# S5 scan loop: first quarter of each chunk's input products issued during the previous chunk's scan, with the tensor and vector loops split to match

A Trainium2 kernel in raw Bass, reviewed for correctness before it was run.

## The reference

~~~python
import math
import jax
import jax.numpy as jnp
from jax import lax
import numpy as np
D_MODEL = 2048
BATCH = 1
SEQ = 256
DEPTH = 1
S5_GROUP_CH = 16
S5_STATE = 64
S5_WIDTH = D_MODEL
S5_GROUPS = S5_WIDTH // S5_GROUP_CH
DT_MIN = 1e-3
DT_MAX = 1e-1
DN_QK_HEADS = 16
DN_V_HEADS = 32
DN_HEAD_DIM = 128
DN_KEY_WIDTH = DN_QK_HEADS * DN_HEAD_DIM
DN_VALUE_WIDTH = DN_V_HEADS * DN_HEAD_DIM
DN_CONV_CH = 2 * DN_KEY_WIDTH + DN_VALUE_WIDTH
DN_CONV = 4
DN_CHUNK = 64
N_EXPERTS = 32
TOP_K = 4
D_EXPERT = 512
SWIGLU_LIMIT = 7.0
SWIGLU_ALPHA = 1.702
MOE_BLOCK = 128
DEEPNORM_ALPHA = (2 * DEPTH) ** 0.25
DEEPNORM_BETA = (8 * DEPTH) ** -0.25
LN_EPS = 1e-5
RMS_EPS = 1e-6
L2_EPS = 1e-6
S5_MAX_REAL = -1e-4
OFF_S5 = 0
OFF_QKV = OFF_S5 + S5_WIDTH
OFF_Z = OFF_QKV + DN_CONV_CH
OFF_BETA = OFF_Z + DN_VALUE_WIDTH
OFF_DECAY = OFF_BETA + DN_V_HEADS
OFF_GATE_S5 = OFF_DECAY + DN_V_HEADS
OFF_GATE_DN = OFF_GATE_S5 + D_MODEL
IN_COLS = OFF_GATE_DN + D_MODEL
kernel_name = 'hybrid_s5_gdn_moe_deepnorm'
def layer_norm(x, g, b):
    xf = x.astype(jnp.float32)
    mu = jnp.mean(xf, axis=-1, keepdims=True)
    var = jnp.mean(jnp.square(xf - mu), axis=-1, keepdims=True)
    y = (xf - mu) * lax.rsqrt(var + LN_EPS) * g.astype(jnp.float32) + b.astype(jnp.float32)
    return y.astype(x.dtype)
def l2_normalize(t):
    return t * lax.rsqrt(jnp.sum(jnp.square(t), axis=-1, keepdims=True) + L2_EPS)
def causal_depthwise_conv(x, w):
    T = x.shape[1]
    K = w.shape[1]
    xp = jnp.pad(x, ((0, 0), (K - 1, 0), (0, 0)))
    out = xp[:, 0:T, :] * w[:, 0]
    for j in range(1, K):
        out = out + xp[:, j:j + T, :] * w[:, j]
    return out
def s5_branch(u, lam_re, lam_im, log_dt, b_re, b_im, c_re, c_im, d_skip, w_glu_a, w_glu_b):
    f32 = jnp.float32
    bsz, T, _ = u.shape
    u = u.astype(f32).reshape(bsz, T, S5_GROUPS, S5_GROUP_CH)
    lre = jnp.minimum(lam_re.astype(f32), S5_MAX_REAL)
    lim = lam_im.astype(f32)
    dt = jnp.exp(log_dt.astype(f32))[:, None]
    mag = jnp.exp(lre * dt)
    a_re = mag * jnp.cos(lim * dt)
    a_im = mag * jnp.sin(lim * dt)
    den = jnp.square(lre) + jnp.square(lim)
    f_re = ((a_re - 1.0) * lre + a_im * lim) / den
    f_im = (a_im * lre - (a_re - 1.0) * lim) / den
    br = b_re.astype(f32)
    bi = b_im.astype(f32)
    bb_re = f_re[..., None] * br - f_im[..., None] * bi
    bb_im = f_re[..., None] * bi + f_im[..., None] * br
    bu_re = jnp.einsum('btgp,gnp->btgn', u, bb_re)
    bu_im = jnp.einsum('btgp,gnp->btgn', u, bb_im)
    lam_bar_re = jnp.broadcast_to(a_re, bu_re.shape)
    lam_bar_im = jnp.broadcast_to(a_im, bu_im.shape)
    def combine(earlier, later):
        ar1, ai1, br1, bi1 = earlier
        ar2, ai2, br2, bi2 = later
        return (ar2 * ar1 - ai2 * ai1,
                ar2 * ai1 + ai2 * ar1,
                ar2 * br1 - ai2 * bi1 + br2,
                ar2 * bi1 + ai2 * br1 + bi2)
    _, _, s_re, s_im = lax.associative_scan(
        combine, (lam_bar_re, lam_bar_im, bu_re, bu_im), axis=1)
    y = (jnp.einsum('btgn,gpn->btgp', s_re, c_re.astype(f32))
         - jnp.einsum('btgn,gpn->btgp', s_im, c_im.astype(f32))
         + d_skip.astype(f32) * u)
    y = jax.nn.gelu(y.reshape(bsz, T, S5_WIDTH))
    return (y @ w_glu_a.astype(f32)) * jax.nn.sigmoid(y @ w_glu_b.astype(f32))
def chunked_gated_delta_rule(q, k, v, g, beta):
    bsz, T, H, dk = q.shape
    dv = v.shape[-1]
    C = DN_CHUNK
    n = T // C
    q = q * (dk ** -0.5)
    def to_chunks(t):
        return t.reshape(bsz, n, C, H, -1).transpose(0, 3, 1, 2, 4)
    q, k, v = to_chunks(q), to_chunks(k), to_chunks(v)
    g = g.reshape(bsz, n, C, H).transpose(0, 3, 1, 2)
    beta = beta.reshape(bsz, n, C, H).transpose(0, 3, 1, 2)
    g = jnp.cumsum(g, axis=-1)
    incl = jnp.tril(jnp.ones((C, C), dtype=bool))
    strict = jnp.tril(jnp.ones((C, C), dtype=bool), -1)
    decay = jnp.exp(jnp.where(incl, g[..., :, None] - g[..., None, :], -jnp.inf))
    kb = k * beta[..., None]
    a_mat = jnp.where(strict, jnp.einsum('bhncd,bhnsd->bhncs', kb, k) * decay, 0.0)
    lower = a_mat + jnp.eye(C, dtype=a_mat.dtype)
    rhs = jnp.concatenate([v * beta[..., None], kb * jnp.exp(g)[..., None]], axis=-1)
    sol = lax.linalg.triangular_solve(lower, rhs, left_side=True, lower=True, unit_diagonal=True)
    u_chunk = sol[..., :dv]
    w_chunk = sol[..., dv:]
    attn_intra = jnp.where(incl, jnp.einsum('bhncd,bhnsd->bhncs', q, k) * decay, 0.0)
    q_dec = q * jnp.exp(g)[..., None]
    k_dec = k * jnp.exp(g[..., -1:] - g)[..., None]
    g_last = jnp.exp(g[..., -1])
    def step(S, xs):
        qd, wc, uc, at, kd, gl = xs
        v_new = uc - jnp.einsum('bhcd,bhde->bhce', wc, S)
        o = jnp.einsum('bhcd,bhde->bhce', qd, S) + jnp.einsum('bhcs,bhse->bhce', at, v_new)
        S = S * gl[..., None, None] + jnp.einsum('bhcd,bhce->bhde', kd, v_new)
        return S, o
    xs = (jnp.moveaxis(q_dec, 2, 0), jnp.moveaxis(w_chunk, 2, 0), jnp.moveaxis(u_chunk, 2, 0),
          jnp.moveaxis(attn_intra, 2, 0), jnp.moveaxis(k_dec, 2, 0), jnp.moveaxis(g_last, 2, 0))
    S0 = jnp.zeros((bsz, H, dk, dv), jnp.float32)
    _, o = lax.scan(step, S0, xs)
    return o.transpose(1, 0, 3, 2, 4).reshape(bsz, T, H, dv)
def deltanet_branch(qkv, z, beta_logit, decay_logit, conv_w, a_log, dt_bias, norm_w, w_dn_out):
    f32 = jnp.float32
    bsz, T, _ = qkv.shape
    qkv = jax.nn.silu(causal_depthwise_conv(qkv.astype(f32), conv_w.astype(f32)))
    q = l2_normalize(qkv[..., :DN_KEY_WIDTH].reshape(bsz, T, DN_QK_HEADS, DN_HEAD_DIM))
    k = l2_normalize(qkv[..., DN_KEY_WIDTH:2 * DN_KEY_WIDTH].reshape(bsz, T, DN_QK_HEADS, DN_HEAD_DIM))
    v = qkv[..., 2 * DN_KEY_WIDTH:].reshape(bsz, T, DN_V_HEADS, DN_HEAD_DIM)
    rep = DN_V_HEADS // DN_QK_HEADS
    q = jnp.repeat(q, rep, axis=2)
    k = jnp.repeat(k, rep, axis=2)
    beta = jax.nn.sigmoid(beta_logit.astype(f32))
    g = -jnp.exp(a_log.astype(f32)) * jax.nn.softplus(decay_logit.astype(f32) + dt_bias.astype(f32))
    o = chunked_gated_delta_rule(q, k, v, g, beta)
    o = o * lax.rsqrt(jnp.mean(jnp.square(o), axis=-1, keepdims=True) + RMS_EPS)
    o = o * norm_w.astype(f32) * jax.nn.silu(z.astype(f32).reshape(bsz, T, DN_V_HEADS, DN_HEAD_DIM))
    return o.reshape(bsz, T, DN_VALUE_WIDTH) @ w_dn_out.astype(f32)
def token_mixer(x, w_in, dn_conv_w, dn_a_log, dn_dt_bias, dn_norm_w, w_dn_out,
                s5_lam_re, s5_lam_im, s5_log_dt, s5_b_re, s5_b_im, s5_c_re, s5_c_im, s5_d,
                w_glu_a, w_glu_b, w_mix_out):
    proj = x @ w_in
    y_s5 = s5_branch(proj[..., OFF_S5:OFF_QKV], s5_lam_re, s5_lam_im, s5_log_dt,
                     s5_b_re, s5_b_im, s5_c_re, s5_c_im, s5_d, w_glu_a, w_glu_b)
    y_dn = deltanet_branch(proj[..., OFF_QKV:OFF_Z], proj[..., OFF_Z:OFF_BETA],
                           proj[..., OFF_BETA:OFF_DECAY], proj[..., OFF_DECAY:OFF_GATE_S5],
                           dn_conv_w, dn_a_log, dn_dt_bias, dn_norm_w, w_dn_out)
    gate_s5 = jax.nn.sigmoid(proj[..., OFF_GATE_S5:OFF_GATE_DN].astype(jnp.float32))
    gate_dn = jax.nn.sigmoid(proj[..., OFF_GATE_DN:IN_COLS].astype(jnp.float32))
    merged = gate_s5 * y_s5 + gate_dn * y_dn
    return (merged @ w_mix_out.astype(jnp.float32)).astype(x.dtype)
def routed_experts(x, w_router, b_router, w_gate, b_gate, w_up, b_up, w_down, b_down):
    bsz, T_seq, D = x.shape
    T = bsz * T_seq
    x2 = x.reshape(T, D)
    logits = x2.astype(jnp.float32) @ w_router.astype(jnp.float32) + b_router.astype(jnp.float32)
    top_val, top_idx = lax.top_k(logits, TOP_K)
    top_w = jax.nn.softmax(top_val, axis=-1)
    TK = T * TOP_K
    flat_e = top_idx.reshape(-1)
    flat_tok = jnp.repeat(jnp.arange(T, dtype=jnp.int32), TOP_K)
    flat_w = top_w.reshape(-1)
    order = jnp.argsort(flat_e)
    se, stok, sw = flat_e[order], flat_tok[order], flat_w[order]
    counts = jnp.bincount(flat_e, length=N_EXPERTS)
    padded = (counts + MOE_BLOCK - 1) // MOE_BLOCK * MOE_BLOCK
    start = jnp.cumsum(counts) - counts
    pend = jnp.cumsum(padded)
    pstart = pend - padded
    dest = pstart[se] + (jnp.arange(TK, dtype=jnp.int32) - start[se])
    n_blocks = -(-TK // MOE_BLOCK) + N_EXPERTS
    n_slots = n_blocks * MOE_BLOCK
    slot_tok = jnp.full((n_slots,), T, jnp.int32).at[dest].set(stok)
    slot_w = jnp.zeros((n_slots,), jnp.float32).at[dest].set(sw)
    block_e = jnp.minimum(jnp.searchsorted(pend, jnp.arange(n_blocks, dtype=jnp.int32) * MOE_BLOCK,
                                           side='right'), N_EXPERTS - 1)
    x_pad = jnp.concatenate([x2, jnp.zeros((1, D), x2.dtype)], axis=0)
    def expert_block(args):
        tok, e = args
        xb = x_pad[tok]
        gate = jnp.minimum(xb @ w_gate[e] + b_gate[e], SWIGLU_LIMIT)
        up = jnp.clip(xb @ w_up[e] + b_up[e], -SWIGLU_LIMIT, SWIGLU_LIMIT)
        h = gate * jax.nn.sigmoid(SWIGLU_ALPHA * gate) * (up + 1.0)
        return h @ w_down[e] + b_down[e]
    y = lax.map(expert_block, (slot_tok.reshape(n_blocks, MOE_BLOCK), block_e))
    y = y.reshape(n_slots, D) * slot_w[:, None]
    out = jax.ops.segment_sum(y, slot_tok, num_segments=T + 1)[:T]
    return out.reshape(bsz, T_seq, D).astype(x.dtype)
def setup_inputs(seed: int = 0) -> dict:
    key = jax.random.key(seed)
    ks = jax.random.split(key, 32)
    f32 = jnp.float32
    L, D = DEPTH, D_MODEL
    def normal(k, shape, scale):
        return jax.random.normal(k, shape, f32) * scale
    def uniform(k, shape, lo, hi):
        return jax.random.uniform(k, shape, f32, lo, hi)
    x = normal(ks[0], (BATCH, SEQ, D), 1.0)
    w_in = normal(ks[1], (L, D, IN_COLS), D ** -0.5)
    dn_conv_w = normal(ks[2], (L, DN_CONV_CH, DN_CONV), DN_CONV ** -0.5)
    dn_a_log = jnp.log(uniform(ks[3], (L, DN_V_HEADS), 1.0, 16.0))
    dn_dt = jnp.exp(uniform(ks[4], (L, DN_V_HEADS), math.log(DT_MIN), math.log(DT_MAX)))
    dn_dt_bias = dn_dt + jnp.log(-jnp.expm1(-dn_dt))
    dn_norm_w = 1.0 + normal(ks[5], (L, DN_HEAD_DIM), 0.02)
    w_dn_out = normal(ks[6], (L, DN_VALUE_WIDTH, D), DN_VALUE_WIDTH ** -0.5)
    s5_lam_re = -0.5 + normal(ks[7], (L, S5_GROUPS, S5_STATE), 0.01)
    s5_lam_im = math.pi * jnp.arange(S5_STATE, dtype=f32) + normal(ks[8], (L, S5_GROUPS, S5_STATE), 0.01)
    s5_log_dt = uniform(ks[9], (L, S5_GROUPS), math.log(DT_MIN), math.log(DT_MAX))
    s5_b_re = normal(ks[10], (L, S5_GROUPS, S5_STATE, S5_GROUP_CH), (2 * S5_GROUP_CH) ** -0.5)
    s5_b_im = normal(ks[11], (L, S5_GROUPS, S5_STATE, S5_GROUP_CH), (2 * S5_GROUP_CH) ** -0.5)
    s5_c_re = normal(ks[12], (L, S5_GROUPS, S5_GROUP_CH, S5_STATE), S5_STATE ** -0.5)
    s5_c_im = normal(ks[13], (L, S5_GROUPS, S5_GROUP_CH, S5_STATE), S5_STATE ** -0.5)
    s5_d = normal(ks[14], (L, S5_GROUPS, S5_GROUP_CH), 1.0)
    w_glu_a = normal(ks[15], (L, S5_WIDTH, D), S5_WIDTH ** -0.5)
    w_glu_b = normal(ks[16], (L, S5_WIDTH, D), S5_WIDTH ** -0.5)
    w_mix_out = normal(ks[17], (L, D, D), D ** -0.5 * DEEPNORM_BETA)
    ln1_g = 1.0 + normal(ks[18], (L, D), 0.02)
    ln1_b = normal(ks[19], (L, D), 0.02)
    w_router = normal(ks[20], (L, D, N_EXPERTS), D ** -0.5)
    b_router = normal(ks[21], (L, N_EXPERTS), 0.01)
    w_gate = normal(ks[22], (L, N_EXPERTS, D, D_EXPERT), D ** -0.5)
    b_gate = normal(ks[23], (L, N_EXPERTS, D_EXPERT), 0.02)
    w_up = normal(ks[24], (L, N_EXPERTS, D, D_EXPERT), D ** -0.5)
    b_up = normal(ks[25], (L, N_EXPERTS, D_EXPERT), 0.02)
    w_down = normal(ks[26], (L, N_EXPERTS, D_EXPERT, D), D_EXPERT ** -0.5 * DEEPNORM_BETA)
    b_down = normal(ks[27], (L, N_EXPERTS, D), 0.02)
    ln2_g = 1.0 + normal(ks[28], (L, D), 0.02)
    ln2_b = normal(ks[29], (L, D), 0.02)
    return {'x': x, 'w_in': w_in, 'dn_conv_w': dn_conv_w, 'dn_a_log': dn_a_log,
            'dn_dt_bias': dn_dt_bias, 'dn_norm_w': dn_norm_w, 'w_dn_out': w_dn_out,
            's5_lam_re': s5_lam_re, 's5_lam_im': s5_lam_im, 's5_log_dt': s5_log_dt,
            's5_b_re': s5_b_re, 's5_b_im': s5_b_im, 's5_c_re': s5_c_re, 's5_c_im': s5_c_im,
            's5_d': s5_d, 'w_glu_a': w_glu_a, 'w_glu_b': w_glu_b, 'w_mix_out': w_mix_out,
            'ln1_g': ln1_g, 'ln1_b': ln1_b, 'w_router': w_router, 'b_router': b_router,
            'w_gate': w_gate, 'b_gate': b_gate, 'w_up': w_up, 'b_up': b_up,
            'w_down': w_down, 'b_down': b_down, 'ln2_g': ln2_g, 'ln2_b': ln2_b}
def reference(x, w_in, dn_conv_w, dn_a_log, dn_dt_bias, dn_norm_w, w_dn_out,
              s5_lam_re, s5_lam_im, s5_log_dt, s5_b_re, s5_b_im, s5_c_re, s5_c_im, s5_d,
              w_glu_a, w_glu_b, w_mix_out, ln1_g, ln1_b, w_router, b_router,
              w_gate, b_gate, w_up, b_up, w_down, b_down, ln2_g, ln2_b):
    h = x
    for l in range(DEPTH):
        mix = token_mixer(h, w_in[l], dn_conv_w[l], dn_a_log[l], dn_dt_bias[l], dn_norm_w[l], w_dn_out[l],
                          s5_lam_re[l], s5_lam_im[l], s5_log_dt[l], s5_b_re[l], s5_b_im[l],
                          s5_c_re[l], s5_c_im[l], s5_d[l], w_glu_a[l], w_glu_b[l], w_mix_out[l])
        h = layer_norm(DEEPNORM_ALPHA * h + mix, ln1_g[l], ln1_b[l])
        ffn = routed_experts(h, w_router[l], b_router[l], w_gate[l], b_gate[l], w_up[l], b_up[l],
                             w_down[l], b_down[l])
        h = layer_norm(DEEPNORM_ALPHA * h + ffn, ln2_g[l], ln2_b[l])
    return h
_drawn_inputs = setup_inputs
def setup_inputs(seed=0):
    import zlib
    import numpy as np
    out = dict(_drawn_inputs(seed))
    spreads = {}
    factors = {'dn_norm_w': 5.195,
     's5_lam_re': 64.0,
     's5_lam_im': 17.291,
     's5_log_dt': 19.44,
     's5_b_re': 36.12,
     's5_b_im': 27.488,
     's5_c_re': 33.072,
     's5_c_im': 26.808,
     'b_router': 3.842,
     'b_gate': 8.0,
     'b_up': 8.0,
     'b_down': 6.417,
     'ln2_g': 7.476,
     'ln2_b': 7.796}
    for name, (base, spread) in spreads.items():
        noise = np.random.default_rng([zlib.crc32(name.encode()), seed]).standard_normal(out[name].shape)
        drawn = base * np.exp(spread * noise) if base else spread * noise
        out[name] = jnp.asarray(drawn.astype(out[name].dtype))
    for name, factor in factors.items():
        out[name] = (out[name] * factor).astype(out[name].dtype)
    return out
~~~

## The kernel before

This version passed the check below.

Parts that the change does not touch are left out, as marked.

~~~python
import math
from contextlib import ExitStack
import concourse.bass as bass
from concourse import mybir
ALU = mybir.AluOpType
ACT = mybir.ActivationFunctionType
F32 = mybir.dt.float32
I32 = mybir.dt.int32
AX_X = mybir.AxisListType.X
P = 128
T = 256
MT = T // P
D = 2048
KD = D // P
SC = 256
RING = 3
H_V, H_QK = 32, 16
GROUPS = 8
GV, GQ = H_V // GROUPS, H_QK // GROUPS
LEVELS = 7
OFF_Q = 2048
OFF_K = OFF_Q + H_QK * P
OFF_V = OFF_K + H_QK * P
OFF_Z = OFF_V + H_V * P
OFF_BD = OFF_Z + H_V * P
OFF_GS5 = OFF_BD + 2 * H_V
OFF_GDN = OFF_GS5 + D
STEPS = 64
NCH = T // STEPS
NJ = 64
N_E, TOP_K, F_E = 32, 4, 512
KF = F_E // P
ALPHA = 2.0 ** 0.25
CAP = 64
LIMIT, SW_ALPHA = 7.0, 1.702
LN_EPS, RMS_EPS, L2_EPS = 1e-5, 1e-6, 1e-6
TWO_PI = 2.0 * math.pi
TWO_PI_HI = 6.28125
TWO_PI_LO = TWO_PI - TWO_PI_HI
PI_SAFE = 3.1415925
S_GROUP = 0
S_U = S_GROUP + 6 * GROUPS
S_DN = S_U + 8
S_GLU = S_DN + 24
S_MIX = S_GLU + 24
U_USE = 2 * GROUPS
DN_USE = U_USE + 3
GLU_USE = DN_USE + 8
GS5_USE = U_USE + 2
MIX_USE = (GLU_USE + 8, GLU_USE + 8, GS5_USE + 8)
def build(nc, x, w_in, conv_w, a_log, dt_bias, norm_w, w_dn, lam_re, lam_im, log_dt, b_re, b_im, c_re, c_im,
# ... lines 52 to 54 left out
    with ExitStack() as ctx:
        def sb(name, shape, dt=F32):
            return ctx.enter_context(nc.sbuf_tensor(name, shape, dt))
        def sem(name):
            return ctx.enter_context(nc.semaphore(name))
        ps = [ctx.enter_context(nc.psum_tensor(f"bank{i}", [P, 512], F32)) for i in range(8)]
# ... lines 61 to 64 left out
        level_mask = masks[:, P:8 * P].rearrange("p (l t) -> p l t", l=LEVELS)
        uch = masks[:, :].rearrange("p (k t) -> p k t", k=KD)
        cw = sb("cw", [P, 64, 4])
        small = sb("small", [P, 448])
# ... lines 69 to 85 left out
        ARENA = 51000
# ... lines 87 to 99 left out
        XT = 12288
        xT = at(XT, KD, T)
        OT = 16384
        oT = at(OT, H_V, T)
        SH = 24576
# ... lines 105 to 117 left out
        R = at(SH + 7936, GV, P)
# ... lines 119 to 132 left out
        SS = at(SS0, STEPS + 1, 2, NJ)
        BT0 = SS0 + (STEPS + 1) * 2 * NJ
        BT = at(BT0, 2, KD, P)
        CT = at(BT0 + 4096, 2, KD, P)
        MG = BT0 + 8192
        mg = at(MG, KD, T)
        TM = MG + 4096
# ... lines 140 to 143 left out
        gdt = at(TM + 512, 512)
        ytmp = at(TM + 1024, 8, STEPS)
        spar = at(MG, 3, P)
        coef = at(MG + 384, 16, NJ)
# ... lines 148 to 159 left out
        GW = at(SH + 8192, KD, F_E)
        UW = at(SH + 16384, KD, F_E)
        DW = at(OT, KF, D)
# ... lines 163 to 211 left out
        s5_loaded, s5_tr, s5_trc, s5_step = sem("s5_loaded"), sem("s5_tr"), sem("s5_trc"), sem("s5_step")
        uch_ready = sem("uch_ready")
        bu_ready, bu_taken, chunk_filled, scan_done = (sem("bu_ready"), sem("bu_taken"), sem("chunk_filled"),
                                                       sem("scan_done"))
        y_ready, y_taken, gd_ready, merged_ready = sem("y_ready"), sem("y_taken"), sem("gd_ready"), sem("merged_ready")
        gelu_done = sem("gelu_done")
        glu_ready, glu_used = sem("glu_ready"), sem("glu_used")
# ... lines 219 to 243 left out
        def _(sp):
# ... lines 245 to 250 left out
            def load_slot(buf, src, bank, taken):
                sp.wait_ge(bank_taken[bank], taken)
                sp.sem_inc(load_free, 1)
                sp.dma_start(ring[:, buf], src).then_inc(slot_loaded[buf], 16)
            with sp.Fori(0, GROUPS) as g:
                for r, col in enumerate((OFF_Q + 256 * g, OFF_K + 256 * g, OFF_V + 512 * g, OFF_V + 256 + 512 * g,
                                         OFF_Z + 512 * g, OFF_Z + 256 + 512 * g)):
# ... lines 258 to 266 left out
            for c, cc in enumerate((c_re, c_im)):
                sp.dma_start(craw[:, c], cc.rearrange("(k a) q n -> (a q) k n", k=KD)).then_inc(s5_loaded, 16)
            sp.dma_start(dsk, d_skip.rearrange("(k a) q -> (a q) k", k=KD), allow_slow_non_contiguous=True).then_inc(s5_loaded, 16)
            with sp.Fori(0, 2) as q:
                for r in range(3):
                    load_slot((S_U + r) % RING, in_rows(w_in[:, ds(768 * q + 256 * r, SC)]), r, U_USE + q + 1)
            for r in range(6, 8):
                load_slot((S_U + r) % RING, in_rows(w_in[:, SC * r:SC * r + SC]), r % 3, U_USE + 3)
            with sp.Fori(0, 8) as c:
                load_slot(S_DN % RING, in_rows(w_in[:, ds(OFF_GDN + SC * c, SC)]), 0, DN_USE + 1 + c)
                for h in range(2):
                    load_slot((S_DN + 1 + h) % RING, tile_rows(w_dn[h * D:h * D + D, ds(SC * c, SC)]), 1,
                              DN_USE + 1 + c)
            with sp.Fori(0, 8) as c:
                load_slot(S_GLU % RING, tile_rows(w_glu_a[:, ds(SC * c, SC)]), 0, GLU_USE + 1 + c)
                load_slot((S_GLU + 1) % RING, tile_rows(w_glu_b[:, ds(SC * c, SC)]), 1, GLU_USE + 1 + c)
# ... lines 283 to 288 left out
            for r in range(1, 2):
                load_slot((S_MIX + r) % RING, tile_rows(w_mix[:, SC * r:SC * r + SC]), r, MIX_USE[r] + 1)
            with sp.Fori(0, 2) as q:
                for r in range(2, 5):
                    load_slot((S_MIX + r) % RING, tile_rows(w_mix[:, ds(768 * q + SC * r, SC)]), r % 3,
# ... lines 294 to 316 left out
            with sp.If(over < 1):
                with sp.Fori(0, N_E - 1) as e:
                    sp.wait_ge(gate_done, e + 1)
                    sp.sem_inc(load_free, 1)
# ... lines 321 to 329 left out
            with sp.If(over > 0):
                with sp.Fori(0, N_E - 1) as e:
                    sp.wait_ge(gate_done, e + 1)
                    sp.sem_inc(load_free, 1)
# ... lines 334 to 347 left out
        def _(pool):
# ... lines 349 to 384 left out
            g.tensor_scalar(halfmask[:, 0:1], halfmask[:, 1:2], -1.0, 1.0, ALU.mult, ALU.add).then_inc(const_ready, 1)
            with pool.Fori(0, GROUPS) as gi:
                for c in range(2):
                    if c == 0:
# ... lines 389 to 417 left out
            g.iota(rt[:, 4], pattern=[[0, MT], [-1, N_E]], base=N_E, channel_multiplier=0,
                   allow_small_or_imprecise_dtypes=True)
            g.iota(slots1, pattern=[[1, CAP]], base=1, channel_multiplier=0, allow_small_or_imprecise_dtypes=True)
            g.memset(upper, 1.0)
            pool.drain()
# ... lines 423 to 427 left out
        def _(pe):
# ... lines 429 to 443 left out
            gl2 = small[:, 128:192]
            mm(ps[0][:, 0:64], upper, gl2, start=True, stop=True)
            mm(ps[0][:, 64:96], ones[:, :], glog[:, 0], start=True, stop=True).then_inc(gcum_ready, 1)
            pe.wait_ge(prologue_done, 1)
            def project(arrived, buf, bank, use, rhs):
                part(arrived, buf, bank, use, rhs, 0, 2 * KD)
            def part(arrived, buf, bank, use, rhs, lo, hi):
# ... lines 451 to 457 left out
                if hi == 2 * KD:
                    last.then_inc(bank_ready[bank], 1)
            with pe.Fori(0, GROUPS) as g:
                for r in range(3):
                    project(16 * (2 * g + 1), r, r, 2 * g, xT)
                pe.wait_ge(sq_ready, g + 1)
                for i in range(2):
                    last = mm(ps[3 + i][:, :], ones[:, :], sq[:, i * 512:i * 512 + 512], start=True, stop=True)
                last.then_inc(ss_ready, 1)
                part(16 * (2 * g + 2), 0, 0, 2 * g + 1, xT, 0, 18)
# ... lines 468 to 471 left out
                def decay_products(c):
                    pe.wait_ge(gu_ready, 2 * g + c + 1)
                    mm(ps[3 + 2 * c][:, :], ones[:, :], gU[:, c].rearrange("p a t -> p (a t)"),
                       start=True, stop=True).then_inc(gb_ready, 1)
                    for i in range(2):
                        for b in range(GQ):
                            last = mm(ps[4 + 2 * c][:, (2 * i + b) * P:(2 * i + b) * P + P],
                                      qkT[:, 1, b, c * P:c * P + P], qkT[:, 1 - i, b, c * P:c * P + P],
                                      start=True, stop=True)
                    last.then_inc(kq_ready, 1)
                def z0(lo, hi):
# ... lines 483 to 495 left out
                for lv in range(LEVELS):
                    for c in range(2):
                        pe.wait_ge(t_ready[c], 8 * g + lv + 1)
                        for a in range(GV):
                            last = mm(ps[3 + 2 * c][:, a * P:a * P + P], At[:, c, a], Ti[:, c, a],
                                      start=True, stop=True)
                        last.then_inc(p_ready[c], 1)
                    z0(16 + 2 * lv, 18 + 2 * lv)
                    for c in range(2):
                        pe.wait_ge(pm_ready[c], 7 * g + lv + 1)
                        for a in range(GV):
                            mm(ps[3 + 2 * c][:, a * P:a * P + P], Tt[:, c, a], Pm[:, c, a], start=True, stop=True)
                        for a in range(GV):
                            last = mm(ps[4 + 2 * c][:, a * P:a * P + P], Pm[:, c, a], Tt[:, c, a],
                                      start=True, stop=True)
                        last.then_inc(x_ready[c], 1)
                    if lv == LEVELS - 1:
# ... lines 513 to 518 left out
                for a in range(GV):
                    last = mm(ps[3][:, a * P:a * P + P], Tt[:, 0, a], vtok[:, 0, a], start=True, stop=True)
                last.then_inc(apply_pe, 1)
                z1(6, 10)
                pe.wait_ge(apply_dve, 3 * g + 1)
                pe.wait_ge(aux_ready, g + 1)
                for a in range(GV):
                    last = mm(ps[4][:, a * P:a * P + P], kdec[:, a], vn[:, 0, a], start=True, stop=True)
                last.then_inc(apply_pe, 1)
                for a in range(GV):
                    last = mm(ps[7][:, a * P:a * P + P], vn[:, 0, a], attn[:, 0, a], start=True, stop=True)
                last.then_inc(apply_pe, 1)
                z1(10, 13)
                pe.wait_ge(apply_act, 3 * g + 1)
                for a in range(GV):
                    last = mm(ps[5][:, a * P:a * P + P], qkT[:, 1, a // 2, P:T], Sst[:, a], start=True, stop=True)
                last.then_inc(apply_pe, 1)
                z1(13, 19)
                pe.wait_ge(apply_dve, 3 * g + 2)
                for a in range(GV):
                    last = mm(ps[3][:, a * P:a * P + P], Tt[:, 1, a], R[:, a], start=True, stop=True)
                last.then_inc(apply_pe, 1)
                z1(19, 23)
                pe.wait_ge(apply_dve, 3 * g + 3)
                for a in range(GV):
                    mm(ps[6][:, a * P:a * P + P], Sst[:, a], qd[:, a], start=True, stop=False)
                    last = mm(ps[6][:, a * P:a * P + P], vn[:, 1, a], attn[:, 1, a], start=False, stop=True)
                last.then_inc(apply_pe, 1)
                z1(23, 2 * KD)
                pe.wait_ge(osq_ready, g + 1)
                for i in range(2):
                    last = mm(ps[3 + i][:, :], ones[:, :], sq[:, i * 512:i * 512 + 512], start=True, stop=True)
                last.then_inc(oss_ready, 1)
            pe.wait_ge(o_ready, GROUPS)
            pe.sem_inc(phase_done[0], 1)
            pe.wait_ge(phase_done[0], 4)
            def u_slot(s_div, r, use):
                project(16 * (s_div + 1), (S_U + r) % RING, r % 3, use, xT)
            with pe.Fori(0, 2) as q:
                for r in range(3):
                    u_slot(S_U // RING + q, r, U_USE + q)
            for r in range(6, 8):
                u_slot((S_U + r) // RING, r, U_USE + 2)
            pe.wait_ge(s5_loaded, 16 * 10)
            pe.wait_ge(s5_step, 1)
            for i in range(3):
                last = tr(ps[3][:, i * NJ:i * NJ + NJ], spar[0:NJ, i, :], ident[0:NJ, 0:NJ])
            last.then_inc(s5_tr, 1)
            for w, (src, need) in enumerate(((bwide, 2), (cwide, 3))):
                pe.wait_ge(s5_step, need)
                for c in range(2):
                    for q4 in range(4):
                        n = w * 8 + c * 4 + q4
                        if n >= 4:
                            pe.wait_ge(s5_trc, n - 3)
                        for k in range(4 * q4, 4 * q4 + 4):
                            piece = (bwide[:, c, 4 * k:4 * k + 4, :].rearrange("p j q -> p (j q)") if w == 0
                                     else cwide[:, c, k].rearrange("p g n -> p (g n)"))
                            last = tr(ps[4 + n % 4][:, (k % 4) * P:(k % 4) * P + P], piece, ident[:, :])
                        last.then_inc(s5_tr, 1)
            pe.wait_ge(s5_trc, 16)
            with pe.Fori(0, NCH) as ch:
                pe.wait_ge(uch_ready, ch + 1)
                for c in range(2):
                    for kh in range(2):
                        pe.wait_ge(bu_taken, 4 * ch + 2 * c + kh + 1)
                        for k in range(8):
                            for i in range(4):
                                last = mm(ps[4 + i][:, k * STEPS:k * STEPS + STEPS],
                                          BT[32 * i:32 * i + 32, c, kh * 8 + k, :],
                                          uch[32 * i:32 * i + 32, kh * 8 + k, :],
                                          start=True, stop=True)
                        last.then_inc(bu_ready, 1)
                for h in range(2):
                    project(16 * ((S_DN // RING + 1) + 2 * ch + h), S_DN % RING, 0, DN_USE + 2 * ch + h, xT)
                    pe.wait_ge(bank_taken[1], DN_USE + 2 * ch + h + 1)
                    for half in range(2):
                        buf = (S_DN + 1 + half) % RING
                        pe.wait_ge(slot_loaded[buf], 16 * ((S_DN + 1 + half) // RING + 1 + 2 * ch + h))
                        for ct in range(2):
                            for k in range(KD):
                                last = mm(ps[1][:, ct * T:ct * T + T], ring[:, buf, k, ct * P:ct * P + P],
                                          oT[:, half * KD + k, :], start=half == 0 and ct == 0 and k == 0,
                                          stop=half == 1 and k == KD - 1, skip_group_check=True)
                    last.then_inc(bank_ready[1], 1)
                pe.wait_ge(scan_done, ch + 1)
                pe.wait_ge(y_taken, ch + 1)
                for k in range(KD):
                    for i in range(4):
                        for c in range(2):
                            last = mm(ps[2 + k // 8][32 * i:32 * i + 32, (k % 8) * STEPS:(k % 8) * STEPS + STEPS],
                                      CT[:, c, k, 32 * i:32 * i + 32], SS[:, 1:STEPS + 1, c, 4 * k + i],
                                      start=c == 0, stop=c == 1)
                last.then_inc(y_ready, 1)
            pe.sem_inc(phase_done[1], 1)
            pe.wait_ge(gelu_done, 1)
            with pe.Fori(0, 8) as c:
                project(16 * (S_GLU // RING + 1 + c), S_GLU % RING, 0, GLU_USE + c, uT)
                project(16 * ((S_GLU + 1) // RING + 1 + c), (S_GLU + 1) % RING, 1, GLU_USE + c, uT)
                project(16 * ((S_GLU + 2) // RING + 1 + c), (S_GLU + 2) % RING, 2, GS5_USE + c, xT)
            pe.sem_inc(phase_done[2], 1)
            pe.wait_ge(phase_done[2], 4)
            def mix_slot(s16, r, use):
                buf, bank = (S_MIX + r) % RING, 3 + r % 3
                pe.wait_ge(slot_loaded[buf], s16)
                pe.wait_ge(bank_taken[r % 3], use)
                for m in range(MT):
                    for k in range(KD):
                        last = mm(ps[bank][:, m * SC:m * SC + SC], mg[:, k, m * P:m * P + P], ring[:, buf, k, :],
                                  start=k == 0, stop=k == KD - 1)
                last.then_inc(bank_ready[r % 3], 1)
            for r in range(2):
                mix_slot(16 * ((S_MIX + r) // RING + 1), r, MIX_USE[r] + 1)
            with pe.Fori(0, 2) as q:
                for r in range(2, 5):
                    mix_slot(16 * ((S_MIX + r) // RING + 1 + q), r, (MIX_USE[r % 3] + (r // 3) + 1) + q)
            pe.sem_inc(phase_done[3], 1)
            pe.wait_ge(h1_ready, 1)
            for i in range(8):
                for j in range(4):
                    k, m = 2 * i + j // 2, j % 2
                    last = tr(ps[i][:, j * P:j * P + P], h1[:, m, k * P:k * P + P], ident[:, :])
                last.then_inc(ht_ready, 1)
            pe.wait_ge(ht_taken, 8)
            pe.wait_ge(rt_loaded, 64)
            for m in range(MT):
                for k in range(KD):
                    last = mm(ps[0][:, m * N_E:m * N_E + N_E], h1T[:, k, m * P:m * P + P], wr[:, k, :],
                              start=k == 0, stop=k == KD - 1)
            last.then_inc(logit_ready, 1)
            pe.wait_ge(wt_ready, 1)
            for m in range(MT):
                last = tr(ps[1][0:N_E, m * P:m * P + P], wt[:, m], ident[:, :])
            last.then_inc(wtt_ready, 1)
            pe.wait_ge(wtt_taken, 1)
            for m in range(MT):
                for n in range(4):
                    last = mm(ps[(2 + 4 * m + n) % 8][:, :], wtT[:, m * P:m * P + P], bdn[0:N_E, n * 512:n * 512 + 512],
                              start=True, stop=True)
            last.then_inc(bd2_ready, 1)
            pe.wait_ge(acc0_ready, 1)
            sel = rt[:, 6]
            mm(ps[2][:, 0:N_E], upper, sel[:, 0], start=True, stop=True)
            mm(ps[2][:, N_E:2 * N_E], ones[:, :], sel[:, 0], start=True, stop=False)
            mm(ps[2][:, N_E:2 * N_E], upper, sel[:, 1], start=False, stop=True)
            mm(ps[2][:, 2 * N_E:3 * N_E], ones[:, :], sel[:, 0], start=True, stop=False)
            mm(ps[2][:, 2 * N_E:3 * N_E], ones[:, :], sel[:, 1], start=False, stop=True).then_inc(pos_ready, 1)
            def gate(e):
                pe.wait_ge(gw_loaded, 16 * e + 16)
# ... lines 668 to 735 left out
            def scatter(e, lo, hi):
                if lo == 0:
                    pe.wait_ge(y_copied, 4 * e + 6)
                for n in range(lo, hi):
                    pe.wait_ge(sc_taken, 8 * e + n + 1)
                    last = mm(ps[(0, 1, 6, 7)[n % 4]][:, :], pwT[0:CAP, (n // 4) * P:(n // 4) * P + P],
                              ysb[0:CAP, (n % 4) * 512:(n % 4) * 512 + 512], start=True, stop=True)
                    last.then_inc(sc_done, 1)
            def sparse(e, more):
                sgate(e, 0, 14)
                sturn(e - 1)
# ... lines 747 to 752 left out
                sup(e, 12, KD)
                if more:
                    gather(e + 1)
                scatter(e - 1, 6, 8)
            pe.wait_ge(flag_ready, 1)
            over = pe.value_load(flag[0:1, 0:1], min_val=0, max_val=1)
            with pe.If(over < 1):
# ... lines 760 to 762 left out
                gather(1)
                with pe.Fori(1, N_E - 1) as e:
                    sparse(e, True)
                sparse(N_E - 1, False)
                sturn(N_E - 1)
                sdown(N_E - 1)
                scatter(N_E - 1, 0, 8)
            with pe.If(over > 0):
                gate(0)
                up(0)
                with pe.Fori(1, N_E) as e:
                    gate(e)
                    down(e - 1)
# ... lines 776 to 778 left out
        def _(act):
            A = nc.scalar.activation
# ... lines 781 to 797 left out
            act.sem_inc(kd_out, 1)
            with act.Fori(0, GROUPS) as g:
                def silu(r):
                    act.wait_ge(conv_ready, 4 * g + r + 1)
# ... lines 802 to 831 left out
                nc.scalar.copy(Sst, ps[4][:, :].rearrange("p (a d) -> p a d", a=GV)).then_inc(apply_act, 1)
                act.wait_ge(apply_pe, 6 * g + 3)
                nc.scalar.copy(oT[:, ds(GV * g, GV), 0:P], ps[7][:, :].rearrange("p (a t) -> p a t", a=GV)).then_inc(apply_act, 1)
                act.wait_ge(apply_pe, 6 * g + 6)
                nc.scalar.copy(oT[:, ds(GV * g, GV), P:T], ps[6][:, :].rearrange("p (a t) -> p a t", a=GV)).then_inc(apply_act, 1)
                act.drain()
                A(sq.rearrange("p (a t) -> p a t", a=GV), oT[:, ds(GV * g, GV), :], ACT.Square).then_inc(osq_ready, 1)
                act.wait_ge(bank_ready[2], 2 * g + 2)
                A(zs[:, 2:4], ps[2][:, :].rearrange("p (h t) -> p h t", h=2), ACT.Silu).then_inc(bank_taken[2], 1)
                act.wait_ge(oss_ready, g + 1)
                for i in range(2):
                    A(rn[:, i * 512:i * 512 + 512], ps[3 + i][:, :], ACT.Ln, scale=1.0 / P, bias=eps_l2)
                act.drain()
                A(rn, rn, ACT.Exp, scale=-0.5).then_inc(orn_ready, 1)
            act.sem_inc(phase_done[0], 1)
            act.wait_ge(phase_done[0], 4)
            def take_u(bank, use, k):
                act.wait_ge(bank_ready[bank], use + 1)
                nc.scalar.copy(uT[:, k, :], ps[bank][:, :].rearrange("p (k t) -> p k t", k=2)).then_inc(bank_taken[bank], 1)
            with act.Fori(0, 2) as q:
                for r in range(3):
                    take_u(r, U_USE + q, ds(6 * q + 2 * r, 2))
            for r in range(6, 8):
                take_u(r % 3, U_USE + 2, slice(2 * r, 2 * r + 2))
            act.wait_ge(s5_dve, 1)
            A(coef[:, 2], coef[:, 2], ACT.Exp)
            act.drain()
            act.sem_inc(s5_act, 1)
            act.wait_ge(s5_dve, 2)
            A(coef[:, 3], coef[:, 3], ACT.Exp)
            A(coef[:, 4], coef[:, 4], ACT.Sin)
            A(coef[:, 5], coef[:, 5], ACT.Sin)
            act.drain()
            act.sem_inc(s5_act, 1)
            for n in range(0, 16):
                act.wait_ge(s5_tr, n + 2)
                dst = (BT if n < 8 else CT)[:, (n // 4) % 2, 4 * (n % 4):4 * (n % 4) + 4, :]
                src = ps[4 + n % 4][:, :].rearrange("p (k m) -> p k m", k=4)
                if n >= 12:
                    A(dst, src, ACT.Copy, scale=-1.0).then_inc(s5_trc, 1)
                else:
                    nc.scalar.copy(dst, src).then_inc(s5_trc, 1)
            act.sem_inc(bu_taken, 1)
            view = SS[:, 1:STEPS + 1].rearrange("p t c (h k i) -> p h c i k t", h=2, i=4)
            with act.Fori(0, NCH) as ch:
                for c in range(2):
                    for kh in range(2):
                        act.wait_ge(bu_ready, 4 * ch + 2 * c + kh + 1)
                        for i in range(4):
                            nc.scalar.copy(view[:, kh, c, i], ps[4 + i][:, :].rearrange("p (k t) -> p k t", k=8))
                        act.drain()
                        act.sem_inc(bu_taken, 1)
                act.sem_inc(chunk_filled, 1)
                for h in range(2):
                    act.wait_ge(bank_ready[0], DN_USE + 1 + 2 * ch + h)
                    act.wait_ge(merged_ready, 2 * ch + h + 1)
                    A(gdt, ps[0][:, :], ACT.Sigmoid)
                    act.drain()
                    act.sem_inc(bank_taken[0], 1)
                    act.sem_inc(gd_ready, 1)
            act.sem_inc(phase_done[1], 1)
            act.wait_ge(y_taken, NCH + 1)
            for i in range(4):
                last = A(uT[:, 4 * i:4 * i + 4], uT[:, 4 * i:4 * i + 4], ACT.Gelu_apprx_tanh)
            act.drain()
            act.sem_inc(gelu_done, 1)
            with act.Fori(0, 8) as c:
                act.wait_ge(glu_used, c + 1)
                act.wait_ge(bank_ready[1], GLU_USE + c + 1)
                A(ta, ps[1][:, :], ACT.Sigmoid).then_inc(bank_taken[1], 1)
                act.wait_ge(bank_ready[2], GS5_USE + 1 + c)
                A(tb, ps[2][:, :], ACT.Sigmoid).then_inc(bank_taken[2], 1)
                act.drain()
                act.sem_inc(glu_ready, 1)
            act.sem_inc(phase_done[2], 1)
            act.sem_inc(phase_done[3], 1)
            for m in range(MT):
                act.wait_ge(ln_step, m + 1)
                v = stats[:, 50:51]
                A(v, v, ACT.Ln, bias=eps_ln)
                act.drain()
                A(v, v, ACT.Exp, scale=-0.5)
                act.drain()
                act.sem_inc(ln_act, 1)
            for i in range(0, 8, 2):
                act.wait_ge(ht_ready, i + 1)
                nc.scalar.copy(h1T[:, 2 * i:2 * i + 2, :], ps[i][:, :].rearrange("p (k t) -> p k t", k=2)).then_inc(ht_taken, 1)
            for r in range(TOP_K):
                act.wait_ge(rexp_in, r + 1)
                A(rm[:, 4 + r], rm[:, 4 + r], ACT.Exp).then_inc(rexp_out, 1)
            def hidden(e):
                act.wait_ge(gate_taken, e + 2)
# ... lines 924 to 946 left out
            with act.If(over < 1):
# ... lines 948 to 950 left out
                sgather(1)
                with act.Fori(1, N_E - 1) as e:
                    sturn(e - 1)
                    shidden(e)
# ... lines 955 to 961 left out
            with act.If(over > 0):
                hidden(0)
                with act.Fori(1, N_E) as e:
                    hidden(e)
                    turn(e - 1)
# ... lines 967 to 976 left out
        def _(dve):
            V = nc.vector
# ... lines 979 to 1007 left out
            dve.sem_inc(prologue_done, 1)
            with dve.Fori(0, GROUPS) as g:
                def conv(r):
                    tile = (GQ * g, H_QK + GQ * g, 2 * H_QK + GV * g, 2 * H_QK + 2 + GV * g)[r]
# ... lines 1012 to 1133 left out
            dve.drain()
            V.tensor_tensor(DEN, X1, X2, ALU.add)
            V.tensor_copy(Arr, ARE.unsqueeze(1).to_broadcast([P, 2, NJ]))
            V.tensor_copy(Aim[:, 1], AIM)
            V.tensor_scalar(Aim[:, 0], AIM, -1.0, None, ALU.mult)
            dve.drain()
            V.reciprocal(X2, DEN)
            V.tensor_scalar(NUM, ARE, -1.0, None, ALU.add)
            dve.drain()
            V.tensor_tensor(FRE, NUM, LRE, ALU.mult)
            V.tensor_tensor(X1, AIM, LIM, ALU.mult)
            dve.drain()
            V.tensor_tensor(FRE, FRE, X1, ALU.add)
            V.tensor_tensor(FIM, AIM, LRE, ALU.mult)
            V.tensor_tensor(DEN, NUM, LIM, ALU.mult)
            dve.drain()
            V.tensor_tensor(FIM, FIM, DEN, ALU.subtract)
            V.tensor_tensor(FRE, FRE, X2, ALU.mult)
            dve.drain()
            V.tensor_tensor(FIM, FIM, X2, ALU.mult)
            V.memset(bwide, 0.0)
            dve.drain()
            fr = FRE.unsqueeze(2).to_broadcast([P, NJ, 16])
            fi = FIM.unsqueeze(2).to_broadcast([P, NJ, 16])
            for c, (p1, p2, op) in enumerate(((0, 1, ALU.subtract), (1, 0, ALU.add))):
                V.tensor_tensor(bb[:, c], braw[:, p1], fr, ALU.mult)
                V.tensor_tensor(bt1, braw[:, p2], fi, ALU.mult)
                dve.drain()
                for g2 in range(2):
                    h = slice(64 * g2, 64 * g2 + 64)
                    V.tensor_tensor(bwide[h, c, :, 16 * g2:16 * g2 + 16], bb[h, c], bt1[h], op)
                dve.drain()
            dve.sem_inc(s5_step, 1)
            for c in range(2):
                for g2 in range(2):
                    V.tensor_scalar(cwide[:, c, :, g2, :], craw[:, c], halfmask[:, g2:g2 + 1], None, ALU.mult)
            dve.drain()
            dve.sem_inc(s5_step, 1)
            dve.wait_ge(s5_trc, 16)
            V.memset(SS[:, 0], 0.0)
            dve.drain()
            dve.sem_inc(y_taken, 1)
            dve.sem_inc(merged_ready, 1)
            with dve.Fori(0, NCH) as ch:
                V.tensor_copy(uch, uT[:, :, ds(STEPS * ch, STEPS)]).then_inc(uch_ready, 1)
                dve.wait_ge(chunk_filled, ch + 1)
                dve.sem_inc(scan_begun, 1)
                for h in range(2):
                    with dve.Fori(h * STEPS // 16, (h + 1) * STEPS // 16) as t8:
                        some = SS[:, ds(8 * t8, 9)]
                        for t in range(8):
                            prev, cur = some[:, t], some[:, t + 1]
                            V.tensor_tensor(m1, Arr, prev, ALU.mult)
                            V.tensor_tensor(m2[:, 0], Aim[:, 0], prev[:, 1], ALU.mult)
                            V.tensor_tensor(m2[:, 1], Aim[:, 1], prev[:, 0], ALU.mult)
                            dve.drain()
                            V.tensor_tensor(cur, cur, m1, ALU.add)
                            dve.drain()
                            V.tensor_tensor(cur, cur, m2, ALU.add)
                            dve.drain()
                    if h == 1:
                        V.tensor_copy(SS[:, 0], SS[:, STEPS])
                        dve.drain()
                        dve.sem_inc(scan_done, 1)
                    dve.wait_ge(bank_ready[1], DN_USE + 1 + 2 * ch + h)
                    dve.wait_ge(gd_ready, 2 * ch + h + 1)
                    V.tensor_tensor(mg[:, ds(4 * ch + 2 * h, 2), :], ps[1][:, :].rearrange("p (k t) -> p k t", k=2),
                                    gdt.rearrange("p (k t) -> p k t", k=2), ALU.mult)
                    dve.drain()
                    dve.sem_inc(bank_taken[1], 1)
                    dve.sem_inc(merged_ready, 1)
                dve.wait_ge(y_ready, ch + 1)
                for kh in range(2):
                    uv = uT[:, kh * 8:kh * 8 + 8, ds(STEPS * ch, STEPS)]
                    V.tensor_tensor(ytmp, uv, dsk[:, kh * 8:kh * 8 + 8].unsqueeze(2).to_broadcast([P, 8, STEPS]), ALU.mult)
                    dve.drain()
                    V.tensor_tensor(uv, ytmp, ps[2 + kh][:, :].rearrange("p (k t) -> p k t", k=8), ALU.add)
                    dve.drain()
                dve.sem_inc(y_taken, 1)
            dve.sem_inc(phase_done[1], 1)
            dve.wait_ge(phase_done[1], 4)
            dve.sem_inc(glu_used, 1)
            with dve.Fori(0, 8) as c:
                dve.wait_ge(glu_ready, c + 1)
                dve.wait_ge(bank_ready[0], GLU_USE + c + 1)
                V.tensor_tensor(ta, ta, ps[0][:, :], ALU.mult)
                dve.drain()
                dve.sem_inc(bank_taken[0], 1)
                V.tensor_tensor(ta, ta, tb, ALU.mult)
                dve.drain()
                mv = mg[:, ds(2 * c, 2), :]
                V.tensor_tensor(mv, mv, ta.rearrange("p (k t) -> p k t", k=2), ALU.add)
                dve.drain()
                dve.sem_inc(glu_used, 1)
            dve.sem_inc(phase_done[2], 1)
            dve.wait_ge(x_loaded, 16)
            def take_mix(r, use, cols):
                dve.wait_ge(bank_ready[r % 3], use)
                hv = h1[:, :, cols]
                V.scalar_tensor_tensor(out=hv, in0=hv, scalar=ALPHA, in1=ps[3 + r % 3][:, :].rearrange("p (m n) -> p m n", m=2),
                                       op0=ALU.mult, op1=ALU.add)
                dve.drain()
                dve.sem_inc(bank_taken[r % 3], 1)
            for r in range(2):
                take_mix(r, MIX_USE[r] + 1, slice(SC * r, SC * r + SC))
            with dve.Fori(0, 2) as q:
                for r in range(2, 5):
                    take_mix(r, MIX_USE[r % 3] + r // 3 + 1 + q, ds(768 * q + SC * r, SC))
            dve.wait_ge(ln_loaded, 32)
            def norm(m, rows, n):
                for i in range(4):
                    V.bn_stats(stats[:, 6 * i:6 * i + 6], h1[:, m, 512 * i:512 * i + 512])
                dve.drain()
                V.bn_aggr(stats[:, 49:51], stats[:, 0:24])
                dve.drain()
                dve.sem_inc(ln_step, 1)
                dve.wait_ge(ln_act, n + 1)
                V.tensor_scalar(h1[:, m], h1[:, m], stats[:, 49:50], stats[:, 50:51], ALU.subtract, ALU.mult)
                dve.drain()
                V.tensor_tensor(h1[:, m], h1[:, m], rows[:, 0], ALU.mult)
                dve.drain()
                V.tensor_tensor(h1[:, m], h1[:, m], rows[:, 1], ALU.add)
                dve.drain()
# ... lines 1257 to 1389 left out
            with dve.If(over < 1):
# ... lines 1391 to 1394 left out
                stake_up(0)
                with dve.Fori(1, N_E - 1) as e:
                    stake_gate(e)
                    select(e + 1)
# ... lines 1399 to 1406 left out
            with dve.If(over > 0):
                take_gate(0)
                take_up(0)
                with dve.Fori(1, N_E) as e:
                    take_gate(e)
                    add_down(e - 1)
# ... lines 1413 to 1421 left out
_INS = ['x', 'w_in', 'dn_conv_w', 'dn_a_log', 'dn_dt_bias', 'dn_norm_w', 'w_dn_out', 's5_lam_re', 's5_lam_im',
# ... lines 1423 to 1425 left out
def kernel(**inputs):
# ... lines 1427 to 1429 left out
    from concourse.bass_utils import run_bass_kernel_spmd as _run
    nc = _bacc.Bacc("TRN2", target_bir_lowering=False, num_devices=1)
    arrays, args = {}, []
    for name in _INS:
        a = _np.ascontiguousarray(inputs[name])
        arrays[f"in_{name}_dram"] = a
        ap = nc.dram_tensor(f"in_{name}_dram", a.shape, _mybir.dt.from_np(a.dtype), kind="ExternalInput").ap()
        args.append(ap if name == 'x' else ap[0])
    o = nc.dram_tensor("out_0_dram", (1, T, D), F32, kind="ExternalOutput").ap()
# ... lines 1439 to 1442 left out
~~~

## The change

The tensor engine used to start a chunk's four input products only after the previous chunk's output products. Now the vector engine copies the next chunk of `uT` into `uch` as soon as the current chunk is filled, and the tensor engine runs quarter 0 of the next chunk while the vector engine is still scanning. The scalar engine therefore finds its first PSUM banks ready and copies them into `SS` once the output products have finished reading it. The last chunk is peeled off, and `y_ready` gets one starting credit from the scalar engine.

~~~diff
--- before.py
+++ after.py
@@ -576,20 +576,21 @@
                                      else cwide[:, c, k].rearrange("p g n -> p (g n)"))
                             last = tr(ps[4 + n % 4][:, (k % 4) * P:(k % 4) * P + P], piece, ident[:, :])
                         last.then_inc(s5_tr, 1)
             pe.wait_ge(s5_trc, 16)
-            with pe.Fori(0, NCH) as ch:
-                pe.wait_ge(uch_ready, ch + 1)
-                for c in range(2):
-                    for kh in range(2):
-                        pe.wait_ge(bu_taken, 4 * ch + 2 * c + kh + 1)
-                        for k in range(8):
-                            for i in range(4):
-                                last = mm(ps[4 + i][:, k * STEPS:k * STEPS + STEPS],
-                                          BT[32 * i:32 * i + 32, c, kh * 8 + k, :],
-                                          uch[32 * i:32 * i + 32, kh * 8 + k, :],
-                                          start=True, stop=True)
-                        last.then_inc(bu_ready, 1)
+            def inputs(ch, r):
+                c, kh = divmod(r, 2)
+                pe.wait_ge(bu_taken, 4 * ch + r + 1)
+                for k in range(8):
+                    for i in range(4):
+                        last = mm(ps[4 + i][:, k * STEPS:k * STEPS + STEPS],
+                                  BT[32 * i:32 * i + 32, c, kh * 8 + k, :],
+                                  uch[32 * i:32 * i + 32, kh * 8 + k, :],
+                                  start=True, stop=True)
+                last.then_inc(bu_ready, 1)
+            def chunk(ch, more):
+                for r in range(1, 4):
+                    inputs(ch, r)
                 for h in range(2):
                     project(16 * ((S_DN // RING + 1) + 2 * ch + h), S_DN % RING, 0, DN_USE + 2 * ch + h, xT)
                     pe.wait_ge(bank_taken[1], DN_USE + 2 * ch + h + 1)
                     for half in range(2):
@@ -600,8 +601,11 @@
                                 last = mm(ps[1][:, ct * T:ct * T + T], ring[:, buf, k, ct * P:ct * P + P],
                                           oT[:, half * KD + k, :], start=half == 0 and ct == 0 and k == 0,
                                           stop=half == 1 and k == KD - 1, skip_group_check=True)
                     last.then_inc(bank_ready[1], 1)
+                if more:
+                    pe.wait_ge(uch_ready, ch + 2)
+                    inputs(ch + 1, 0)
                 pe.wait_ge(scan_done, ch + 1)
                 pe.wait_ge(y_taken, ch + 1)
                 for k in range(KD):
                     for i in range(4):
@@ -609,8 +613,13 @@
                             last = mm(ps[2 + k // 8][32 * i:32 * i + 32, (k % 8) * STEPS:(k % 8) * STEPS + STEPS],
                                       CT[:, c, k, 32 * i:32 * i + 32], SS[:, 1:STEPS + 1, c, 4 * k + i],
                                       start=c == 0, stop=c == 1)
                 last.then_inc(y_ready, 1)
+            pe.wait_ge(uch_ready, 1)
+            inputs(0, 0)
+            with pe.Fori(0, NCH - 1) as ch:
+                chunk(ch, True)
+            chunk(NCH - 1, False)
             pe.sem_inc(phase_done[1], 1)
             pe.wait_ge(gelu_done, 1)
             with pe.Fori(0, 8) as c:
                 project(16 * (S_GLU // RING + 1 + c), S_GLU % RING, 0, GLU_USE + c, uT)
@@ -871,13 +880,16 @@
                     A(dst, src, ACT.Copy, scale=-1.0).then_inc(s5_trc, 1)
                 else:
                     nc.scalar.copy(dst, src).then_inc(s5_trc, 1)
             act.sem_inc(bu_taken, 1)
+            act.sem_inc(y_ready, 1)
             view = SS[:, 1:STEPS + 1].rearrange("p t c (h k i) -> p h c i k t", h=2, i=4)
             with act.Fori(0, NCH) as ch:
                 for c in range(2):
                     for kh in range(2):
                         act.wait_ge(bu_ready, 4 * ch + 2 * c + kh + 1)
+                        if c == kh == 0:
+                            act.wait_ge(y_ready, ch + 1)
                         for i in range(4):
                             nc.scalar.copy(view[:, kh, c, i], ps[4 + i][:, :].rearrange("p (k t) -> p k t", k=8))
                         act.drain()
                         act.sem_inc(bu_taken, 1)
@@ -1173,12 +1185,15 @@
             V.memset(SS[:, 0], 0.0)
             dve.drain()
             dve.sem_inc(y_taken, 1)
             dve.sem_inc(merged_ready, 1)
-            with dve.Fori(0, NCH) as ch:
+            def take_chunk(ch):
                 V.tensor_copy(uch, uT[:, :, ds(STEPS * ch, STEPS)]).then_inc(uch_ready, 1)
+            def chunk(ch, more):
                 dve.wait_ge(chunk_filled, ch + 1)
                 dve.sem_inc(scan_begun, 1)
+                if more:
+                    take_chunk(ch + 1)
                 for h in range(2):
                     with dve.Fori(h * STEPS // 16, (h + 1) * STEPS // 16) as t8:
                         some = SS[:, ds(8 * t8, 9)]
                         for t in range(8):
@@ -1201,16 +1216,20 @@
                                     gdt.rearrange("p (k t) -> p k t", k=2), ALU.mult)
                     dve.drain()
                     dve.sem_inc(bank_taken[1], 1)
                     dve.sem_inc(merged_ready, 1)
-                dve.wait_ge(y_ready, ch + 1)
+                dve.wait_ge(y_ready, ch + 2)
                 for kh in range(2):
                     uv = uT[:, kh * 8:kh * 8 + 8, ds(STEPS * ch, STEPS)]
                     V.tensor_tensor(ytmp, uv, dsk[:, kh * 8:kh * 8 + 8].unsqueeze(2).to_broadcast([P, 8, STEPS]), ALU.mult)
                     dve.drain()
                     V.tensor_tensor(uv, ytmp, ps[2 + kh][:, :].rearrange("p (k t) -> p k t", k=8), ALU.add)
                     dve.drain()
                 dve.sem_inc(y_taken, 1)
+            take_chunk(0)
+            with dve.Fori(0, NCH - 1) as ch:
+                chunk(ch, True)
+            chunk(NCH - 1, False)
             dve.sem_inc(phase_done[1], 1)
             dve.wait_ge(phase_done[1], 4)
             dve.sem_inc(glu_used, 1)
             with dve.Fori(0, 8) as c:
~~~

## The check

The check is the build for the chip, then a run in the instruction-level simulator with its race detector on. The run must end, and the outputs must be finite and agree with the reference within bounds. The ways it can end:

A. it passes
B. a data race: two accesses to the same memory (SBUF, PSUM or DRAM) that nothing orders, a PSUM bank conflict among them
C. a semaphore race: a wait that different increments can meet, or an increment or clear that is not ordered with a wait and can change what the wait sees
D. deadlock or hang: instructions wait on each other for ever, whether the build finds the cycle, the simulator stops, or the run times out
E. NaN or inf turns up in an output or on the way
F. wrong values: finite, but they differ from the reference by more than the check allows
G. a read of memory that was never written or still holds another tile's data, or an access out of bounds
H. the build refuses the kernel: no space, an operand or instruction that the hardware rules do not allow, or a check of the builder such as low-precision accumulation
I. the chip stops the program with an error

## The review, before the run

**`SS`, write after read (highest risk).** Before the change, `bu_ready` for chunk ch+1 followed chunk ch's output products in tensor order, and that protected `SS`. Quarter 0 now runs ahead of them, so this protection is gone.

The replacement is `act.wait_ge(y_ready, ch + 1)` before the first copy. With the scalar engine's credit, `y_ready` is 1 at the start and 1+n after n output passes. Chunk 1 waits for 2, which is chunk 0's output pass complete. That pass itself waited on `scan_done`, raised after `SS[:, STEPS]` was copied to `SS[:, 0]` and drained. Vector accesses are therefore ordered before the overwrite too. Quarters 1 to 3 follow on the same engine.

**`uch`, a single buffer.** `take_chunk(ch + 1)` overwrites it after `dve.wait_ge(chunk_filled, ch + 1)`. The scalar engine raises `chunk_filled` after seeing `bu_ready` at 4ch+4, so all four quarters of chunk ch have been read. The tensor engine reads the new contents only after `pe.wait_ge(uch_ready, ch + 2)`. The counts are 1 from `take_chunk(0)` and one more per trip for ch = 0..2, total 4. The tensor waits are 1, then 2, 3, 4.

**PSUM banks 4 to 7.** `inputs(ch + 1, 0)` waits for `bu_taken` at 4(ch+1)+1 = 4ch+5. That is the starting credit plus all four drained copies of chunk ch. For r = 1..3 the waits are 4ch+2..4ch+4, as before. `bu_ready` still rises once per quarter, 16 in all, in the order the scalar engine consumes it.

**Banks 0 to 3.** Output products still wait for `y_taken` at ch+1 before writing banks 2 and 3. The projections in banks 0 and 1 keep their waits.

**`y_ready`, raised by two engines.** The place to suspect a semaphore race is the scalar credit against the first tensor increment. The credit comes before `chunk_filled` in scalar order. The vector engine needs `chunk_filled` before it raises `scan_done`, and the tensor engine needs `scan_done` before its `y_ready`. The increments are ordered.

The vector wait is now `ch + 2`, which matches 1+(ch+1). Tensor increment n+1 needs a scan that needs the scalar engine's earlier wait to have passed, and it needs `y_taken` from after the vector wait. No later increment can meet an earlier wait.

**Deadlock.** At the new early issue the tensor engine needs `uch_ready` (given right after `chunk_filled`) and `bu_taken` 4ch+5 (already given). Neither depends on the output pass. The scalar engine then blocks on `y_ready`, which the tensor engine raises without needing another scalar copy. Quarter 1 waits for the scalar engine only after that. The sigmoids and merges of chunk ch come before the block in scalar order, so no cycle closes.

**`uT`.** The early copy reads columns STEPS·(ch+1) onward. Chunk ch's output update writes columns STEPS·ch to STEPS·ch+63. They are disjoint, and both are vector instructions. The largest start is 64·3 = 192, which ends at 256.

**Peeled trip.** `chunk(NCH - 1, False)` takes no further `uch` and issues no early quarter. `scan_begun`, `chunk_filled`, `scan_done`, `merged_ready` and `y_taken` keep their totals, so `act.wait_ge(y_taken, NCH + 1)` still holds. `ds` with a plain integer start is newly used on this path and should be an ordinary slice. `last` is local in each helper.

**Numerics.** The products, operands and order of additions in the recurrence are unchanged. The matmul flags are the same.

**Least trust.** The `y_ready` credit: any wait on this semaphore in the omitted lines would now be off by one. None is visible.

A 0.88, B 0.04, C 0.03, D 0.02, E 0.00, F 0.01, G 0.005, H 0.015, I 0.00.

Forecast: A.

## The result

The version passed the check.

## Which parts matter

Each of these was run through the same check:

- the change without its part at lines 613 to 875 (from `pe.sem_inc(phase_done[1], 1)`) of the kernel before: deadlocked ("DeadlockException: Deadlock detected! / simulate(): machine quiescent with 8 timeline(s) still parked — deadlock: /   core 0 I-1390: parked on SemWait { wait: SyncWait { sync_type: semaphore, id: 178, ant_name: Some("gelu_done"), wait_mode: sem_ge_imm, wait_value: Some(1), wait_reg: None }, receive_overhead_ns: 12 }")
- the change without its part at lines 1205 to 1213 (from `dve.wait_ge(y_ready, ch + 1)`) of the kernel before: deadlocked ("DeadlockException: Deadlock detected! / simulate(): machine quiescent with 8 timeline(s) still parked — deadlock: /   core 0 I-1388: parked on SemWait { wait: SyncWait { sync_type: semaphore, id: 169, ant_name: Some("uch_ready"), wait_mode: sem_ge_imm, wait_value: Some(1), wait_reg: None }, receive_overhead_ns: 12 }")

## Why

The version passes because each order that the old issue sequence gave for free is replaced by an explicit wait, and the counts agree over all four trips.

**`SS`.** Previously the tensor engine raised `bu_ready` for chunk ch+1 after chunk ch's output products, so the scalar engine could not refill `SS` early. Quarter 0 now comes before those products in tensor order. The new `act.wait_ge(y_ready, ch + 1)` stands before the first copy of a trip.

- `y_ready` is 1 after the scalar credit and 1+n after n output passes, so trip 1 waits for chunk 0's pass.
- The pass signals on its last matmul. The Trainium skill page "TensorE: Matmul & The Clock Gate" says matmuls complete in program order, so this covers all the reads.
- The vector engine's use of `SS` ends before `scan_done`, which the pass waited for. Quarters 1 to 3 follow the wait on the same engine.

**`uch`.** `take_chunk(ch + 1)` comes after `dve.wait_ge(chunk_filled, ch + 1)`. The scalar engine raises `chunk_filled` only after `bu_ready` has reached 4ch+4, so all four quarters have read the old contents. The tensor engine waits for `uch_ready` at 1, then 2, 3 and 4. The vector engine raises it four times.

**Banks 4 to 7.** Early quarter 0 waits for `bu_taken` at 4ch+5: the starting credit plus four drained quarters per chunk, chunks 0 to ch. In tensor order it also follows both projections of chunk ch. The second of these waits for the vector engine's merge at h = 0, which follows the first half of the scan. The early quarter can therefore overlap the second half of the scan at best.

**The credit and the vector wait.** These belong together.

- With the credit alone missing, the scalar engine would wait on trip 0 for `y_ready` of 1. Its `chunk_filled` comes later in its own code. The tensor increment needs `scan_done`, which needs `chunk_filled`. That would be a deadlock (not run).
- With the vector wait left at `ch + 1`, the credit alone would satisfy it on trip 0. The vector engine could then read banks 2 and 3 while the tensor engine writes them (not run).

**The two runs with a part left out.** Both removed whole call sites.

- The part at lines 613 to 875 holds the tensor engine's calls of `inputs` and `chunk` as well as the scalar credit. Without it, the helpers are defined and never called. In tensor order `pe.wait_ge(gelu_done, 1)` is then reached with no `bu_ready` raised. In scalar order the `bu_ready` wait stands before `act.sem_inc(gelu_done, 1)`. So the tensor engine waits for the scalar engine, which waits for products that are never issued. The tool names the `gelu_done` wait.
- The part at lines 1205 to 1213 holds the `ch + 2` wait and the vector engine's calls. Without it, `take_chunk` never runs. In tensor order `pe.wait_ge(uch_ready, 1)` precedes `inputs(0, 0)`. In vector order nothing before or after raises `uch_ready`. The tool names that wait.

These runs show that the calls are needed. They do not isolate the credit, the `ch + 2` count or the scalar engine's new wait; those rest on the trace above and on the passing race detector. The other seven parked timelines are not printed. No timing is shown.

## On a chip

A simulator pass leaves open whether any tensor write to banks 4 to 7 overlaps a scalar read on silicon; the code orders them by `bu_ready` on a quarter's last matmul and `bu_taken` after `act.drain()`, and the Trainium skill page "PSUM — Partial Sum Buffer" says a real overlap raises an error and mostly gives the reader wrong data. Whether the earlier quarter saves time on a chip is shown by nothing here.

## The review in hindsight

The forecast was right. The deciding step was to see that moving quarter 0 removed the old protection of `SS`, and then to follow `y_ready` with numbers: "1 at the start and 1+n after n output passes". The second useful step was to show that the two engines' increments of `y_ready` are ordered and that no later increment can meet an earlier wait. That closed both the data race and the semaphore race.

One sentence is loose: "The sigmoids and merges of chunk ch come before the block in scalar order". Merges run on the vector engine, and the merge at h = 1 waits for `gd_ready`, so it may still be running when the scalar engine blocks. The conclusion holds for another reason: that merge waits on other engines only for `gd_ready`, already raised by the scalar engine before it blocks, and `bank_ready[1]`, issued by the tensor engine before the early quarter; and the output pass that frees the scalar engine needs `scan_done`, which the vector engine raises before that merge.

The review also did not say that the early quarter sits behind a projection that needs half the scan done. This affects the overlap, not correctness.

## What to carry to other kernels

When work is moved ahead on one engine, list what its old position ordered implicitly, and find the explicit wait that now does so; here that is `SS` and the scalar engine's wait on `y_ready`. When a starting credit is added to a semaphore, recount every wait on it on every engine, including those that already existed. When a loop body is turned into a helper, check that each engine still calls it: the two runs without the call sites both ended in deadlock.
